# A change to a kernel

A Trainium2 kernel in raw Bass. Each change is traced through the code before it is run; then its result is given, and at the end why.

## The inputs

From the reference program:

~~~python
D_MODEL = 1024
BATCH = 1
SEQ = 1024
DEPTH = 1
POOL_WINDOWS = (2, 4, 8, 16)
N_POOL_GROUPS = len(POOL_WINDOWS)
POOL_WIDTH = D_MODEL
POOL_GROUP = POOL_WIDTH // N_POOL_GROUPS
HEAD_DIM = 64
N_Q_HEADS = D_MODEL // HEAD_DIM
N_KV_HEADS = 2
GQA_GROUP = N_Q_HEADS // N_KV_HEADS
WINDOW = 128
BLOCK = 128
ROPE_DIM = HEAD_DIM // 4
ROPE_THETA = 500000.0
Q_WIDTH = N_Q_HEADS * HEAD_DIM
KV_WIDTH = N_KV_HEADS * HEAD_DIM
D_FF = 2816
CONV_WIDTH = 3
EPS = 1e-6
IN_WIDTH = POOL_WIDTH + Q_WIDTH + 2 * KV_WIDTH + 2 * D_MODEL
DEPTH_2 = 2
CTX_LEN = 256
GRID_W = 64
Q_BLOCK = 128
ROPE_THETA_2 = 10000.0
NORM_EPS = 1e-6
N_MIXERS = 2
GQA_HEADS = 16
GQA_KV_HEADS = 4
GQA_GROUP_2 = GQA_HEADS // GQA_KV_HEADS
GQA_HEAD_DIM = 64
GQA_WIDTH = GQA_HEADS * GQA_HEAD_DIM
GQA_KV_WIDTH = GQA_KV_HEADS * GQA_HEAD_DIM
GQA_IN_COLS = 2 * GQA_KV_WIDTH + 2 * GQA_WIDTH
GQA_CTX_COLS = 2 * GQA_KV_WIDTH
MLA_HEADS = 16
MLA_NOPE = 64
MLA_ROPE = 32
MLA_V = 64
MLA_Q_LORA = 384
def setup_inputs(seed=0):
    out = dict(first_inputs(seed))
    for name, value in second_inputs(seed + 1).items():
        if name != "x":
            out[name + "_2"] = value
    return out
def setup_inputs(seed=0):
    import zlib
    import numpy as np
    out = dict(_drawn_inputs(seed))
    spreads = {}
    factors = {'b_gate': 2.956,
     'q_norm': 8.0,
     'k_norm': 8.0,
     'sinks': 8.0,
     'conv_b': 4.179,
     'ctx_2': 8.0,
     'c_ctx_2': 4.734,
     'l0_b_mod_2': 8.0,
     'l0_norm_2': 8.0,
     'l0_q_norm_2': 8.0,
     'l0_k_norm_2': 8.0,
     'l1_b_mod_2': 8.0,
     'l1_norm_2': 8.0,
     'l1_kv_a_norm_2': 8.0,
     'l1_q_a_norm_2': 8.0,
     'l1_w_q_b_2': 5.495,
     'l1_q_norm_2': 8.0,
     'l1_k_nope_norm_2': 8.0,
     'l1_k_rope_norm_2': 8.0}
    for name, (base, spread) in spreads.items():
        noise = np.random.default_rng([zlib.crc32(name.encode()), seed]).standard_normal(out[name].shape)
        drawn = base * np.exp(spread * noise) if base else spread * noise
        out[name] = __import__('jax').numpy.asarray(drawn.astype(out[name].dtype))
    for name, factor in factors.items():
        out[name] = (out[name] * factor).astype(out[name].dtype)
    return out
~~~

## The kernel

This version passes the check below. Parts that the changes do not touch are left out, as marked.

~~~python
from contextlib import ExitStack
import numpy as np
import concourse.bass as bass
from concourse import mybir
F32 = mybir.dt.float32
R32 = mybir.dt.float32r
I32 = mybir.dt.int32
ALU = mybir.AluOpType
ACT = mybir.ActivationFunctionType
AX = mybir.AxisListType
P = 128
D = 1024
# ... lines 13 to 58 left out
class Stream:
    def __init__(self, spec, p0, u0):
        self.name, self.array, self.first, self.panels, self.cols, upp = spec
        self.units_of = {"kv": [2, 8], "l0_v": [10, 0]}.get(self.name) or [upp] * self.panels
        self.upp = upp
        self.p0, self.u0 = p0, u0
        self.units = sum(self.units_of)
STREAMS = []
_p = _u = 0
for _spec in PLAN:
    STREAMS.append(Stream(_spec, _p, _u))
    _p += STREAMS[-1].panels
    _u += STREAMS[-1].units
STREAM = {s.name: s for s in STREAMS}
for _i, _s in enumerate(STREAMS):
    _s.next = STREAMS[_i + 1] if _i + 1 < len(STREAMS) else None
    _s.prev = STREAMS[_i - 1] if _i else None
SPLIT_CREDIT = 2
EVAC_CREDIT = 4
def mixed_program(nc, A, out):
    ctx = ExitStack()
    with ctx:
        counts = {}
        def sem(name):
            return ctx.enter_context(nc.semaphore(name))
        def dram(name, shape):
            return nc.dram_tensor(name, shape, F32, kind="Internal").ap()
        class Scope:
            def __init__(self):
                self.stack = ExitStack()
            def sb(self, name, shape, dt=F32):
                return self.stack.enter_context(nc.sbuf_tensor(name, shape, dt))
            def close(self):
                self.stack.close()
        base = Scope()
        X = base.sb("X", [P, KT, N])
        w_stage = [base.sb(f"w_stage{s}", [P, 1024]) for s in range(2)]
        w_hi = [base.sb(f"w_hi{s}", [P, 1024], R32) for s in range(2)]
        w_lo = [base.sb(f"w_lo{s}", [P, 1024], R32) for s in range(2)]
        VEC = base.sb("VEC", [P, NVEC])
        MOD = base.sb("MOD", [P, 48, 2])
        MOD_A = [base.sb(f"MOD_A{l}", [P, KT, 2]) for l in range(2)]
        ident = base.sb("ident", [P, P], R32)
        ident_f = base.sb("ident_f", [P, P])
        ones = base.sb("ones", [P, P], R32)
        blocks = base.sb("blocks", [P, P], R32)
        zero = base.sb("zero", [P, 1])
        cond_s = base.sb("cond_s", [P, KT, 2])
        PB = [ctx.enter_context(nc.psum_tensor(f"PB{b}", [P, C], F32)) for b in range(3)]
        PMX = ctx.enter_context(nc.psum_tensor("PMX", [P, 3 * C], F32))
        PD = [ctx.enter_context(nc.psum_tensor(f"PD{b}", [P, C], F32)) for b in range(2)]
        BANK = [PB[0][:, :], PB[1][:, :], PB[2][:, :], PMX[:, 0:C]]
        SIDE = [PD[0][:, :], PD[1][:, :]]
        def vec(name, k=0, rows=P):
            at = VEC_AT[name] + k
            return VEC[0:rows, at:at + 1]
        gate_d = dram("gate_d", (KT, P, N))
        qh_d, ql_d = dram("qh_d", ((HEADS + 1) * 96, N)), dram("ql_d", ((HEADS + 1) * 96, N))
        kh_d, kl_d = dram("kh_d", ((HEADS + 1) * 64, N)), dram("kl_d", ((HEADS + 1) * 64, N))
        krh_d, krl_d = dram("krh_d", (32, N)), dram("krl_d", (32, N))
        vh_d, vl_d = dram("vh_d", (N // P, P, 1088)), dram("vl_d", (N // P, P, 1088))
        w_loaded = [sem(f"w_loaded{s}") for s in range(2)]
        w_hi_done = sem("w_hi_done")
        w_split = sem("w_split")
        units_done = sem("units_done")
        unit_evac = sem("unit_evac")
        phase_end = sem("phase_end")
        vec_loaded = sem("vec_loaded")
        x_loaded = [sem(f"x_loaded{h}") for h in range(2)]
        ended = {}
        def end_phase(eng, name, wait=True):
            k = ended[name] = ended.get(name, 0) + 1
            eng.drain().then_inc(phase_end, 1)
            if not wait:
                return
            eng.wait_ge(phase_end, 4 * k)
        def pairs(eng, count, body):
            if count > 1:
                with eng.Fori(0, count - 1) as i:
                    body(i, False)
            body(count - 1, True)
        def panel_src(st, idx):
            return A[st.array][st.first + idx, :, :]
        def load_next(sp, st, i, last):
            for s in range(2):
                nxt, idx = (st.next, s) if last else (st, i * 2 + 2 + s)
                if nxt is None:
                    return
                sp.wait_ge(w_split, idx + (SPLIT_CREDIT + nxt.p0 - 1))
                sp.dma_start(w_stage[s][:, 0:nxt.cols], panel_src(nxt, idx)).then_inc(w_loaded[s], 16)
        def split_panel(pool, st, s, pair, used, idx):
            pool.wait_ge(w_loaded[s], pair * 16 + 16)
            if used is not None:
                pool.wait_ge(units_done, used)
            z = zero[:, 0:1].to_broadcast([P, st.cols])
            pool.tensor_tensor(w_hi[s][:, 0:st.cols], w_stage[s][:, 0:st.cols], z, ALU.add).then_inc(w_hi_done, 1)
            pool.wait_ge(w_hi_done, idx + (st.p0 + 1))
            pool.tensor_tensor(w_lo[s][:, 0:st.cols], w_stage[s][:, 0:st.cols],
                               w_hi[s][:, 0:st.cols].bitcast(F32), ALU.subtract).then_inc(w_split, 1)
        def split_stream(pool, st):
            def body(i, last):
                for s in range(2):
                    if not last:
                        split_panel(pool, st, s, i + (st.p0 // 2 + 1), i * (2 * st.upp) + (st.u0 + (s + 1) * st.upp),
                                    i * 2 + 2 + s)
                    elif st.next is not None:
                        done = st.u0 + sum(st.units_of[:st.panels - 1 + s])
                        split_panel(pool, st.next, s, st.next.p0 // 2, done, s)
            pairs(pool, st.panels // 2, body)
        def ring_sp(sp, st, beside=None):
            def body(i, last):
                if beside is not None:
                    beside(i)
                load_next(sp, st, i, last)
            pairs(sp, st.panels // 2, body)
        def split3(pe, ps, wh, wl, xh, xl, first, last):
            pe.matmul(ps, wh, xh, start=first, stop=False)
            pe.matmul(ps, wh, xl, start=False, stop=False)
            return pe.matmul(ps, wl, xh, start=False, stop=last)
        def unit_begin(pe, n, bank_lag):
            pe.wait_ge(unit_evac, n + (EVAC_CREDIT + 1 - bank_lag))
        def project(pe, st, chunks, HH, HL, banks, kt=KT, ready=None, beside=None):
            def body(i, last):
                for s in range(2):
                    pe.wait_ge(w_split, i * 2 + (SPLIT_CREDIT + st.p0 + s + 1))
                    for c, (o, n) in enumerate(chunks):
                        u = s * len(chunks) + c
                        unit_begin(pe, i * st.upp * 2 + (st.u0 + u), banks)
                        ps = BANK[u % banks][:, 0:n]
                        for k in range(kt):
                            if ready is not None and s == 0:
                                ready(c, k)
                            w = slice(k * P, (k + 1) * P)
                            mm = split3(pe, ps, w_hi[s][:, w], w_lo[s][:, w], HH[:, k, o:o + n], HL[:, k, o:o + n],
                                        k == 0, k == kt - 1)
                        mm.then_inc(units_done, 1)
                if beside is not None:
                    beside(i)
            pairs(pe, st.panels // 2, body)
        def add_residual(dve, st, chunks, banks, gate=None):
            U = 2 * len(chunks)
            dve.wait_ge(unit_evac, EVAC_CREDIT + st.u0)
            with dve.Fori(0, st.panels // 2) as i:
                for u in range(U):
                    s, c = divmod(u, len(chunks))
                    o, n = chunks[c]
                    dve.wait_ge(units_done, i * U + (st.u0 + u + 1))
                    x = X[:, bass.ds(i * 2 + s, 1), o:o + n].rearrange("p o n -> p (o n)")
                    ps = BANK[u % banks][:, 0:n]
                    if gate is None:
                        dve.tensor_tensor(x, ps, x, ALU.add).then_inc(unit_evac, 1)
                    else:
                        dve.scalar_tensor_tensor(out=x, in0=ps, scalar=gate(i * 2 + s, c), in1=x, op0=ALU.mult,
                                                 op1=ALU.add).then_inc(unit_evac, 1)
# ... lines 213 to 215 left out
        cond_ready = sem("cond_ready")
        const_ready = sem("const_ready")
# ... lines 218 to 233 left out
        def setup_dve(dve):
            dve.sem_inc(mod_read, 2)
            dve.sem_inc(unit_evac, EVAC_CREDIT)
# ... lines 237 to 245 left out
        mod_loaded = [sem(f"mod_loaded{s}") for s in range(2)]
        mod_done, mod_read, mod_params = sem("mod_done"), sem("mod_read"), sem("mod_params")
# ... lines 248 to 272 left out
        norm_sems = [sem(f"norm_{x}") for x in ("squares", "sum", "rsqrt", "scaled", "hi", "lo")]
# ... lines 274 to 361 left out
        corr_loaded = sem("corr_loaded")
        pool_pad = sem("pool_pad")
        pool_win = sem("pool_window")
        pool_res = sem("pool_result")
        pool_hi, pool_lo = sem("pool_hi_done"), sem("pool_lo_done")
# ... lines 367 to 371 left out
        def pool_pe(pe):
            for half in range(2):
# ... lines 374 to 377 left out
                for s in range(2):
                    pe.wait_ge(w_split, SPLIT_CREDIT + st.p0 + s + 1)
                    for m in range(2):
                        for c, (o, n) in enumerate(CHUNKS_X):
                            u = s * 4 + m * 2 + c
                            unit_begin(pe, st.u0 + u, 4)
# ... lines 384 to 388 left out
        def pool_act(act):
            for half in range(2):
                st = STREAM["u_" + "ab"[half]]
                for t in range(4):
# ... lines 393 to 395 left out
                    for c in range(2):
                        act.wait_ge(units_done, st.u0 + 2 * t + c + 1)
                        act.activation(UP[:, PAD + c * C:PAD + c * C + C], BANK[(2 * t + c) % 4], ACT.Copy)\
                           .then_inc(unit_evac, 1)
                    act.wait_ge(pool_res, j + 1)
                    if half:
                        act.wait_ge(units_done, STREAM["pool_a"].u0 + 8)
# ... lines 403 to 405 left out
                for u in range(8):
                    act.wait_ge(units_done, st.u0 + u + 1)
                    tile = half * 4 + u // 2
                    act.activation(MIX[:, tile, (u % 2) * C:(u % 2) * C + C], BANK[u % 4], ACT.Copy,
                                   scale=vec("pool_scale", tile)).then_inc(unit_evac, 1)
        def pool_dve(dve):
# ... lines 412 to 416 left out
            for j in range(8):
                g = j // 2
                u0 = STREAM["u_" + "ab"[j // 4]].u0 + 2 * (j % 4) + 2
                dve.wait_ge(unit_evac, EVAC_CREDIT + u0)
# ... lines 421 to 442 left out
        gate_used = sem("gate_used")
        gate_ready = sem("gate_ready")
        gate_stored = [sem(f"gate_stored{b}") for b in range(4)]
# ... lines 446 to 461 left out
        def gates_act(act):
            for part in range(2):
                st = STREAM[("gate_pool", "gate_attn")[part]]
                with act.Fori(0, 4) as i:
                    for u in range(4):
                        act.wait_ge(unit_evac, i * 4 + (EVAC_CREDIT + st.u0 + u + 1))
                        act.activation(G[u][:, :], G[u][:, :], ACT.Sigmoid).then_inc(gate_ready, 1)
        def gates_dve(dve):
# ... lines 470 to 472 left out
            def bias(i, u, part):
                st = STREAM[("gate_pool", "gate_attn")[part]]
                dve.wait_ge(units_done, i * 4 + (st.u0 + u + 1))
# ... lines 476 to 480 left out
                dve.tensor_scalar(G[u][:, :], BANK[u], VEC[:, bass.ds(i * 2 + at, 1)], None, ALU.add)\
                   .then_inc(unit_evac, 1)
# ... lines 483 to 500 left out
        head_sems = [sem(f"heads_{x}") for x in ("squares", "mean", "rsqrt", "link", "split", "stored0", "stored1")]
        heads_before = [0, 0]
        class Heads:
# ... lines 504 to 511 left out
            def act_raw(self, act, j, b, ps, n):
# ... lines 513 to 515 left out
                act.activation(self.b.ZG[b][0:r, 0:n], ps, ACT.Copy, scale=self.gain).then_inc(unit_evac, 1)
# ... lines 517 to 522 left out
            def dve_finish(self, dve, evac, j, b, o, n, pair):
# ... lines 524 to 530 left out
                dve.wait_ge(unit_evac, evac)
# ... lines 532 to 560 left out
        def body_units(st, chunks, per_panel=1):
            return [(s, m, c, o, n) for s in range(2) for m in range(per_panel) for c, (o, n) in enumerate(chunks)]
        def lagged(eng, st, U, begin, finish, finish_first=False):
# ... lines 564 to 572 left out
            pairs(eng, st.panels // 2, body)
        def heads_act(act, hd, st, chunks, banks, per_panel=1):
# ... lines 575 to 577 left out
            def begin(i, u):
                n = units[u][4]
                act.wait_ge(units_done, i * U + (st.u0 + u + 1))
                hd.act_raw(act, i * U + u, u % 2, BANK[u % banks][0:hd.rows, 0:n], n)
            lagged(act, st, U, begin, lambda i, u: hd.act_scale(act, i * U + u, u % 2, units[u][4]), finish_first=True)
        def heads_dve(dve, hd, st, chunks, per_panel=1):
# ... lines 584 to 586 left out
            def body(i, last):
                for u in range(U):
                    hd.dve_finish(dve, i * U + (EVAC_CREDIT + st.u0 + u + 1), i * U + u, u % 2, units[u][3], units[u][4],
                                  i * (U // 2) + u // 2)
            pairs(dve, st.panels // 2, body)
        def heads_pe(pe, hd, st, chunks, banks, HH, HL, kt=KT, per_panel=1, width=P, ready=None):
            units = body_units(st, chunks, per_panel)
            U = len(units)
            def products(i, u):
# ... lines 596 to 598 left out
                unit_begin(pe, i * U + (st.u0 + u), banks)
# ... lines 600 to 608 left out
        def heads_sp(sp, hd, st, chunks, stores, per_panel=1):
# ... lines 610 to 620 left out
        class Values:
            def __init__(self, name, scope, width):
# ... lines 623 to 625 left out
                self.hi, self.stored = sem(f"{name}_hi"), [sem(f"{name}_stored{b}") for b in range(2)]
            def units(self, tiles, panels):
                return [(s, t) for s in range(panels) for t in range(tiles)]
            def pe(self, pe, st, first, panels, tiles, u_first, HH, HL, kt, banks):
                for j, (s, t) in enumerate(self.units(tiles, panels)):
# ... lines 631 to 633 left out
                    unit_begin(pe, st.u0 + u_first + j, banks)
# ... lines 635 to 641 left out
            def act(self, act, st, panels, tiles, u_first, banks):
                for j, _ in enumerate(self.units(tiles, panels)):
                    act.wait_ge(units_done, st.u0 + u_first + j + 1)
# ... lines 645 to 647 left out
            def dve(self, dve, st, panels, tiles, u_first, banks):
                for j, _ in enumerate(self.units(tiles, panels)):
                    dve.wait_ge(self.hi, j + 1)
                    dve.tensor_tensor(self.VL[j % 2][:, :], BANK[(u_first + j) % banks][:, 0:self.width],
                                      self.VH[j % 2][:, :].bitcast(F32), ALU.subtract).then_inc(unit_evac, 1)
            def sp(self, sp, st, panels, tiles, u_first):
                for j, (s, t) in enumerate(self.units(tiles, panels)):
                    sp.wait_ge(unit_evac, EVAC_CREDIT + st.u0 + u_first + j + 1)
# ... lines 656 to 667 left out
        pos_loaded, rope_link, rope_sin = sem("pos_loaded"), sem("rope_link"), sem("rope_sin")
# ... lines 669 to 725 left out
        def kv1_pe(pe):
            st = STREAM["kv"]
            pe.wait_ge(w_split, SPLIT_CREDIT + st.p0 + 1)
            for c, (o, n) in enumerate(CHUNKS_X):
                unit_begin(pe, st.u0 + c, 4)
# ... lines 731 to 738 left out
        def kv1_act(act):
            st = STREAM["kv"]
            for c, (o, n) in enumerate(CHUNKS_X):
                act.wait_ge(units_done, st.u0 + c + 1)
# ... lines 743 to 746 left out
        def kv1_dve(dve):
            st = STREAM["kv"]
            heads_k1.begin(dve)
            for c, (o, n) in enumerate(CHUNKS_X):
                heads_k1.dve_finish(dve, EVAC_CREDIT + st.u0 + c + 1, c, c, o, n, 0)
# ... lines 752 to 783 left out
        a1 = {x: sem("swa_" + x) for x in (
            "masks", "const", "kv", "max", "masked", "link", "mlink", "tlink", "diag", "bcast", "row", "sinks", "scores", "exp", "hi",
            "lo", "pv", "den", "rden", "fin")}
        a1_q = [sem(f"swa_q_loaded{q}") for q in range(2)]
        a1_g = [sem(f"swa_g_loaded{q}") for q in range(2)]
        CR_SCORES, CR_FIN, CR_LO, CR_PV, CR_EXP, CR_MASKED, CR_BC, CR_ROW, CR_DEN = 16, 8, 4, 4, 2, 2, 2, 2, 4
        def swa_bodies(eng, body):
            for g in range(2):
                with eng.Fori(0, 2) as i:
# ... lines 793 to 1003 left out
        class MixSplit:
            def __init__(self, name, scope, src, n):
# ... lines 1006 to 1008 left out
                self.hi, self.lo = sem(f"{name}_hi_done"), sem(f"{name}_lo_done")
# ... lines 1010 to 1035 left out
        conv_pad, conv_step, silu_done, hidden = sem("conv_pad"), sem("conv_step"), sem("silu_done"), sem("hidden")
# ... lines 1037 to 1045 left out
            for g, (f0, nf) in enumerate(FFN_GROUPS):
                project(pe, STREAM[f"up{g}"], CHUNKS_X, FH, FL, 4, ready=norm2.ready(pe) if g == 0 else None,
                        beside=lambda i: mods_pe(pe, i + MOD_PAIRS[g]))
                project(pe, STREAM[f"down{g}"], CHUNKS_X, HIDH, HIDL, 4, kt=nf,
                        ready=lambda c, k: pe.wait_ge(hidden, CR_HID + 3 * (f0 + k + 1)))
                if g < 2:
                    mods_pe(pe, MOD_PAIRS[g] + 6)
        def ffn_act(act):
            act.wait_ge(conv_pad, 2)
            for g, (f0, nf) in enumerate(FFN_GROUPS):
                st = STREAM[f"up{g}"]
                act.wait_ge(unit_evac, EVAC_CREDIT + st.u0)
                with act.Fori(0, nf) as i:
                    for u in range(4):
                        s, c = divmod(u, 2)
                        act.wait_ge(units_done, i * 4 + (st.u0 + u + 1))
                        if c == 0:
                            act.wait_ge(conv_step, i * 6 + (6 * f0 + 3 * s + 3))
                        act.activation(CU[s][:, 2 + c * C:2 + c * C + C], BANK[u], ACT.Copy).then_inc(unit_evac, 1)
                        if u == 2:
                            act.wait_ge(conv_step, i * 6 + (6 * f0 + CR_CONV + 3))
                            act.activation(CY[0][:, :], CY[0][:, :], ACT.Silu).then_inc(silu_done, 1)
        def ffn_dve(dve):
            for s in range(2):
                dve.memset(CU[s][:, 0:2], 0.0).then_inc(conv_pad, 1)
            dve.sem_inc(conv_step, CR_CONV)
            dve.sem_inc(hidden, CR_HID)
            for g, (f0, nf) in enumerate(FFN_GROUPS):
                st = STREAM[f"up{g}"]
                with dve.Fori(0, nf) as i:
                    for s in range(2):
                        dve.wait_ge(unit_evac, i * 4 + (EVAC_CREDIT + st.u0 + 2 * s + 2))
                        dve.wait_ge(hidden, i * 3 + (3 * f0 + CR_HID))
                        at, col = VEC_AT["conv_w"], s * FT + f0
                        y = CY[s][:, :]
                        def w(j):
                            return VEC[:, bass.ds(i + (at + j * 2 * FT + col), 1)]
                        dve.tensor_scalar(y, CU[s][:, 2:2 + S], w(2), VEC[:, bass.ds(i + (VEC_AT["conv_b"] + col), 1)],
                                          ALU.mult, ALU.add).then_inc(conv_step, 1)
                        for j in (1, 0):
                            dve.wait_ge(conv_step, i * 6 + (6 * f0 + CR_CONV + 3 * s + 2 - j))
                            dve.scalar_tensor_tensor(out=y, in0=CU[s][:, j:j + S], scalar=w(j), in1=y,
                                                     op0=ALU.mult, op1=ALU.add).then_inc(conv_step, 1)
                    dve.wait_ge(conv_step, i * 6 + (6 * f0 + CR_CONV + 6))
                    dve.wait_ge(silu_done, i + (f0 + 1))
                    h, l = [t[:, bass.ds(i, 1), :].rearrange("p o n -> p (o n)") for t in (HIDH, HIDL)]
                    dve.tensor_tensor(h, CY[0][:, :], CY[1][:, :], ALU.mult).then_inc(hidden, 1)
                    dve.wait_ge(hidden, i * 3 + (3 * f0 + CR_HID + 1))
                    dve.tensor_tensor(CY[1][:, :], CY[0][:, :], CY[1][:, :], ALU.mult).then_inc(hidden, 1)
                    dve.wait_ge(hidden, i * 3 + (3 * f0 + CR_HID + 2))
                    dve.tensor_tensor(l, CY[1][:, :], h.bitcast(F32), ALU.subtract).then_inc(hidden, 1)
                    mods_dve(dve, i + MOD_PAIRS[g])
                add_residual(dve, STREAM[f"down{g}"], CHUNKS_X, 4)
                if g < 2:
                    mods_dve(dve, MOD_PAIRS[g] + 6)
            mods_finish(dve)
        class SiluGates:
            def __init__(self, name, scope, st, chunks, banks):
                self.st, self.chunks, self.banks = st, chunks, banks
                self.U = 2 * len(chunks)
# ... lines 1106 to 1111 stand in the diff
                    act.sem_inc(self.stored[u], 16)
                with act.Fori(0, self.st.panels // 2) as i:
                    for u in range(self.U):
                        n = self.chunks[u % len(self.chunks)][1]
                        act.wait_ge(units_done, i * self.U + (self.st.u0 + u + 1))
                        act.wait_ge(self.stored[u], i * 16 + 16)
                        act.activation(self.G[u][:, 0:n], BANK[u % self.banks][:, 0:n], ACT.Silu).then_inc(unit_evac, 1)
            def sp(self, sp):
                def body(i, last):
                    load_next(sp, self.st, i, last)
                    for u in range(self.U):
                        s, c = divmod(u, len(self.chunks))
                        o, n = self.chunks[c]
                        sp.wait_ge(unit_evac, i * self.U + (EVAC_CREDIT + self.st.u0 + u + 1))
                        sp.dma_start(gate_d[bass.ds(i * 2 + s, 1), :, o:o + n].rearrange("o p n -> (o p) n"),
                                     self.G[u][:, 0:n]).then_inc(self.stored[u], 16)
                pairs(sp, self.st.panels // 2, body)
                for u in range(self.U):
                    sp.wait_ge(self.stored[u], 16 * (self.st.panels // 2 + 1))
        CR_PV2, CR_SC, CR_B, CR_E, CR_ROW2, CR_R, CR_N, CR_FIN2 = 4, 1, 2, 2, 1, 1, 2, 1
        class Attention:
            LAG = 3
            def __init__(self, name, scope, chunks, keys, scale, layout, mix):
                self.name, self.chunks, self.keys, self.scale, self.mix = name, chunks, keys, scale, mix
                self.mla = layout == "mla"
                kr, qr = ((97, 96), (97, 96)) if self.mla else ((P, 65), (P, 65))
                self.row = 96 if self.mla else 64
                self.K = [[scope.sb(f"{name}_k{a}{q}", [kr[a], N], R32) for a in range(2)] for q in range(2)]
                self.Q = [[scope.sb(f"{name}_q{a}{q}", [qr[a], chunks[-1][0] + chunks[-1][1]], R32) for a in range(2)] for q in range(2)]
                self.V = [[scope.sb(f"{name}_v{a}{q}", [P, N // P, P], R32) for a in range(2)] for q in range(2)]
                self.G = scope.sb(f"{name}_gate", [P, chunks[-1][0] + chunks[-1][1]])
                self.PF = [scope.sb(f"{name}_pf{b}", [P, C]) for b in range(4)]
                self.PH = [scope.sb(f"{name}_ph{b}", [P, C], R32) for b in range(4)]
                self.PL = [scope.sb(f"{name}_pl{b}", [P, C], R32) for b in range(4)]
                self.D = [scope.sb(f"{name}_d{b}", [P, 4, P], R32) for b in range(2)]
                self.M = [scope.sb(f"{name}_m{b}", [P, 4]) for b in range(2)]
                self.dim = 96 if self.mla else 64
                self.nq = chunks[-1][0] + chunks[-1][1]
                self.load_inc = 16 * (6 if self.mla else 8)
                self.const_n = 6 + (64 if self.mla else 0)
                self.RD = scope.sb(f"{name}_rd", [64, C])
                self.T = scope.sb(f"{name}_t", [P, C])
                self.loaded = [sem(f"{name}_loaded{q}") for q in range(2)]
                self.gate_loaded = sem(f"{name}_gate_loaded")
                (self.const, self.max, self.red, self.diag, self.bcast, self.row_done, self.scores, self.exp, self.hi,
                 self.lo_pool, self.lo_dve, self.pv, self.rden, self.norm, self.fin) = [sem(f"{name}_{x}") for x in (
                     "const", "max", "red", "diag", "bcast", "row", "scores", "exp", "hi", "lo_pool", "lo_dve", "pv",
                     "rden", "norm", "fin")]
                self.S = [PB[0], PB[1]]
                self.BC = PB[2]
                self.O = [PD[0], PD[1]]
                self.steps = [(q, c, t, x == 0, x == len(keys[c]) - 1) for q in range(2) for c in range(len(chunks))
                              for x, t in enumerate(keys[c])]
                self.SB = len(self.steps)
                self.NC = len(chunks)
                if self.mla:
                    plan = [(2 * t, "max", (0, 1), t) for t in range(4)] + [(9, "bcast", (0, 1), 0)]
                    plan += [(10 + 2 * t, "max", (1, 0), t) for t in range(4)] + [(19, "bcast", (1, 0), 0)]
                else:
                    plan = [(2 * t, "max", (0, 1), t) for t in range(4)] + [(9, "bcast", (0, 1), 0)]
# ... lines 1172 to 1189 left out
            def run(self, eng, step, finish):
# ... lines 1191 to 1197 left out
                pairs(eng, HEADS // 2, body)
            def wait_lo(self, eng, i, k):
# ... lines 1200 to 1204 left out
                eng.wait_ge(self.lo_dve if mine else self.lo_pool, i * n + (b * n + count))
# ... lines 1206 to 1342 left out
            def low(self, eng, i, k):
                n = self.chunks[self.steps[k][1]][1]
                eng.wait_ge(self.hi, i * self.SB + (k + 1))
                eng.tensor_tensor(self.PL[k % 4][:, 0:n], self.PF[k % 4][:, 0:n], self.PH[k % 4][:, 0:n].bitcast(F32),
# ... lines 1347 to 1391 left out
                    maxima(0, 0, t, 0, t)
                diag(0, 0, 0, 3)
                def step(i, k, last):
                    for kind, q, c, t, g, tile, over in self.tasks(k, last):
                        if kind == "max":
                            maxima(i, c, t, g, tile)
                            if t == self.chunks[c][1] // P - 1:
                                diag(i, c, g, tile)
                    if k and self.dve_lo(k - 1):
                        self.low(dve, i, k - 1)
                self.run(dve, step, lambda i, k: final(i, k) if self.steps[k][4] else None)
        def modulated(l):
            return (lambda k, c: MOD_A[l][:, k, c // 2:c // 2 + 1],
                    lambda k, c: MOD[:, 24 * l + k, c // 2:c // 2 + 1])
        lay0 = Scope()
        LH = lay0.sb("l0_hi", [P, KT, N], R32)
        LL = lay0.sb("l0_lo", [P, KT, N], R32)
        tmp = Scope()
        l0norm = Norm("l0norm", tmp, CHUNKS_ALL, *modulated(0), LH, LL)
        tmp.close()
        TAB0 = [lay0.sb(f"l0_table{t}", [P, N]) for t in range(2)]
        tables_loaded = sem("tables_loaded")
        tmp = Scope()
        hb0 = HeadBuffers("heads0", tmp)
        MASK_GQA = [r ^ 16 for r in range(32)]
        heads_q0 = Heads(24, hb0, P, 64, vec("l0_q_gain"), blocks[:, :], TAB0, MASK_GQA)
        heads_k0 = Heads(6, hb0, P, 64, vec("l0_k_gain"), blocks[:, :], TAB0, MASK_GQA)
        tmp.close()
        tmp = Scope()
        values0 = Values("l0v", tmp, 256)
        gates0 = SiluGates("l0_gate", tmp, STREAM["l0_g"], CHUNKS_ALL, 3)
        tmp.close()
        lay0.close()
        def l0q_sp(sp):
            for t in range(2):
                sp.dma_start(TAB0[t][:, :], A["tables"][t, :, :]).then_inc(tables_loaded, 16)
            heads_sp(sp, heads_q0, STREAM["l0_q"], CHUNKS_ALL,
                     lambda i, s, m, o, n: (slice(0, P), rows_of(qh_d, i * 256 + s * P, P, o, n),
                                            rows_of(ql_d, i * 256 + s * P, P, o, n)))
        def l0q_pe(pe):
            heads_pe(pe, heads_q0, STREAM["l0_q"], CHUNKS_ALL, 3, LH, LL, ready=l0norm.ready(pe))
        def l0q_act(act):
            heads_act(act, heads_q0, STREAM["l0_q"], CHUNKS_ALL, 3)
        def l0q_dve(dve):
            dve.wait_ge(tables_loaded, 32)
            heads_dve(dve, heads_q0, STREAM["l0_q"], CHUNKS_ALL)
        def l0k_sp(sp):
            heads_sp(sp, heads_k0, STREAM["l0_k"], CHUNKS_ALL,
                     lambda i, s, m, o, n: (slice(0, P), rows_of(kh_d, s * P, P, o, n), rows_of(kl_d, s * P, P, o, n)))
        def l0k_pe(pe):
            heads_pe(pe, heads_k0, STREAM["l0_k"], CHUNKS_ALL, 3, LH, LL)
        def l0k_act(act):
            heads_act(act, heads_k0, STREAM["l0_k"], CHUNKS_ALL, 3)
        def l0k_dve(dve):
            heads_dve(dve, heads_k0, STREAM["l0_k"], CHUNKS_ALL)
        NT = N // P
        def l0v_sp(sp):
            load_next(sp, STREAM["l0_v"], 0, True)
            values0.sp(sp, STREAM["l0_v"], 1, NT, 0)
# ... lines 1451 to 1456 stand in the diff
                for k in range(KT):
                    w = slice(k % 4 * 256, k % 4 * 256 + 256)
                    mm = split3(pe, BANK[t % 4][:, 0:256], LH[:, k, tok], LL[:, k, tok], w_hi[k // 4][:, w],
                                w_lo[k // 4][:, w], k == 0, k == KT - 1)
                mm.then_inc(units_done, 1)
        def l0v_act(act):
            values0.act(act, STREAM["l0_v"], 1, NT, 0, 4)
        def l0v_dve(dve):
            values0.dve(dve, STREAM["l0_v"], 1, NT, 0, 4)
        mix0 = Scope()
        MIX0 = mix0.sb("MIX0", [P, KT, N])
        tmp = Scope()
        gqa = Attention("gqa", tmp, CHUNKS_ALL, (range(NT), range(NT), range(S // P, NT)), 64 ** -0.5, "gqa", MIX0)
        tmp.close()
        tmp = Scope()
        split_l0 = MixSplit("mix_l0", tmp, MIX0, N)
        tmp.close()
        mix0.close()
        def l0_gate(n, c):
            return MOD[:, :, c // 2:c // 2 + 1][:, bass.ds(n + 16, 1), :].rearrange("p o n -> p (o n)")
        lora = Scope()
        RAW = lora.sb("lora_raw", [P, 6, N])
        tmp = Scope()
        EH = tmp.sb("l1_hi", [P, KT, N], R32)
        EL = tmp.sb("l1_lo", [P, KT, N], R32)
        tmp2 = Scope()
        l1norm = Norm("l1norm", tmp2, CHUNKS_ALL, *modulated(1), EH, EL)
        tmp2.close()
        tmp2 = Scope()
        gates1 = SiluGates("l1_gate", tmp2, STREAM["l1_g"], CHUNKS_X, 4)
        tmp2.close()
        tmp.close()
        KVH, KVL = [lora.sb(f"kva_{x}", [P, 2, N], R32) for x in ("hi", "lo")]
        QAH, QAL = [lora.sb(f"qa_{x}", [P, 3, S], R32) for x in ("hi", "lo")]
        TAB1 = [lora.sb(f"l1_table{t}", [P, N]) for t in range(2)]
        tables1_loaded, kr_link, kr_stored = sem("tables1_loaded"), sem("kr_link"), sem("kr_stored")
        tmp = Scope()
        KRH, KRL = [tmp.sb(f"kr_{x}", [P, 1, N], R32) for x in ("hi", "lo")]
        KRY, KRS = [tmp.sb(f"kr_{x}", [P, N]) for x in ("y", "swapped")]
        tmp2 = Scope()
        no_shift = lambda k, c: zero[:, :]
        norm_kv = Norm("norm_kv", tmp2, CHUNKS_ALL, lambda k, c: vec("l1_kv_gain", k), no_shift, KVH, KVL, RAW, 0, 2, 2 * P)
        tmp2.close()
        tmp2 = Scope()
        norm_qa = Norm("norm_qa", tmp2, CHUNKS_X, lambda k, c: vec("l1_qa_gain", k), no_shift, QAH, QAL, RAW, 3, 3, 3 * P)
        tmp2.close()
        tmp2 = Scope()
        norm_kr = Norm("norm_kr", tmp2, CHUNKS_ALL, lambda k, c: vec("l1_kr_gain"), no_shift, KRH, KRL, RAW, 2, 1, P)
        tmp2.close()
        tmp.close()
        MASK_MLA = [r ^ 8 for r in range(32)]
        tmp = Scope()
        hb1 = HeadBuffers("heads_l1", tmp)
        heads_kn = Heads(24, hb1, P, 64, vec("l1_kn_gain"), blocks[:, :], None, None)
        heads_ql = Heads(32, hb1, 96, 96, vec("l1_q_gain", rows=96), ones[0:96, 0:96], TAB1, MASK_MLA)
        values_l1 = Values("l1v", tmp, C)
        tmp.close()
        lora.close()
        def l1a_pe(pe):
            project(pe, STREAM["l1_a"], CHUNKS_ALL, EH, EL, 3, ready=l1norm.ready(pe))
        def l1a_act(act):
            for u in range(18):
                t, c = divmod(u, 3)
                o, n = CHUNKS_ALL[c]
                act.wait_ge(units_done, STREAM["l1_a"].u0 + u + 1)
                act.activation(RAW[:, t, o:o + n], BANK[c][:, 0:n], ACT.Copy).then_inc(unit_evac, 1)
# ... lines 1523 to 1584 left out
        out_stored = sem("out_stored")
        def l1_gate(n, c):
            return MOD[:, :, 0:1][:, bass.ds(n + 40, 1), :].rearrange("p o n -> p (o n)")
        def store_out(sp):
            st = STREAM["l1_out"]
            def body(i, last):
                load_next(sp, st, i, last)
                for u in range(4):
                    s, c = divmod(u, 2)
                    sp.wait_ge(unit_evac, i * 4 + (EVAC_CREDIT + st.u0 + u + 1))
# ... lines 1595 to 1721 left out
            end_phase(dve, "dve")
            gates_dve(dve)
            end_phase(dve, "dve")
            rope1_dve(dve)
            end_phase(dve, "dve")
            heads_dve(dve, heads_q1, STREAM["q"], CHUNKS_X)
            end_phase(dve, "dve")
            kv1_dve(dve)
            end_phase(dve, "dve")
            swa_dve(dve)
            end_phase(dve, "dve")
            split1.dve(dve)
            add_residual(dve, STREAM["out"], CHUNKS_X, 4)
            end_phase(dve, "dve")
            norm2.dve(dve)
            end_phase(dve, "dve")
            ffn_dve(dve)
            end_phase(dve, "dve")
            l0norm.dve(dve)
            end_phase(dve, "dve")
            l0q_dve(dve)
            end_phase(dve, "dve")
            l0k_dve(dve)
            end_phase(dve, "dve")
            l0v_dve(dve)
            end_phase(dve, "dve")
            end_phase(dve, "dve")
            gqa.dve(dve)
            end_phase(dve, "dve")
            split_l0.dve(dve)
            add_residual(dve, STREAM["l0_out"], CHUNKS_ALL, 3, gate=l0_gate)
            end_phase(dve, "dve")
            l1norm.dve(dve)
            end_phase(dve, "dve")
            end_phase(dve, "dve")
            end_phase(dve, "dve")
            norm_kv.dve(dve)
            end_phase(dve, "dve")
            norm_qa.dve(dve)
            end_phase(dve, "dve")
            norm_kr.dve(dve)
            rotate_kr(dve)
            end_phase(dve, "dve")
            l1kn_dve(dve)
            end_phase(dve, "dve")
            l1v_dve(dve)
            end_phase(dve, "dve")
            l1q_dve(dve)
            end_phase(dve, "dve")
            mla.dve(dve)
            end_phase(dve, "dve")
            split_l1.dve(dve)
            add_residual(dve, STREAM["l1_out"], CHUNKS_X, 4, gate=l1_gate)
        @block.tensor
        def _(pe):
            setup_pe(pe)
            end_phase(pe, "pe")
            norm1.pe(pe)
            end_phase(pe, "pe", wait=False)
# ... lines 1781 to 1790 stand in the diff
            end_phase(pe, "pe")
            split1.pe(pe, STREAM["out"], CHUNKS_X, 4)
            end_phase(pe, "pe")
            norm2.pe(pe)
            end_phase(pe, "pe", wait=False)
            ffn_pe(pe)
            end_phase(pe, "pe")
# ... lines 1798 to 1808 stand in the diff
            end_phase(pe, "pe")
            split_l0.pe(pe, STREAM["l0_out"], CHUNKS_ALL, 3)
            end_phase(pe, "pe")
# ... lines 1812 to 1830 stand in the diff
            end_phase(pe, "pe")
            split_l1.pe(pe, STREAM["l1_out"], CHUNKS_X, 4)
        @block.gpsimd
        def _(pool):
            setup_pool(pool)
            for name in ("u_a", "pool_a", "u_b", "pool_b", "gate_pool", "gate_attn", "q", "kv",):
                split_stream(pool, STREAM[name])
            pool.wait_ge(phase_end, 4 * 7)
            swa_pool(pool)
            for name in ("out", "up0", "down0", "up1", "down1", "up2", "down2", "up3", "down3", "l0_q", "l0_k", "l0_v", "l0_g",):
                split_stream(pool, STREAM[name])
            pool.wait_ge(phase_end, 4 * 16)
            gqa.pool(pool)
            for name in ("l0_out", "l1_a", "l1_g", "l1_kn", "l1_v", "l1_q",):
                split_stream(pool, STREAM[name])
            pool.wait_ge(phase_end, 4 * 27)
            mla.pool(pool)
            for name in ("l1_out",):
                split_stream(pool, STREAM[name])
def _panels(w, width, kt=None):
    k, m = w.shape
    return np.ascontiguousarray(w.reshape(k // P, P, m // width, width).transpose(2, 1, 0, 3)).reshape(m // width, P, -1)
def _columns(v):
    return v.reshape(-1, P).T
def _tokens(a):
    return a.T.reshape(KT, P, -1).transpose(1, 0, 2)
def _axial(rot):
    axis = rot // 2
    inv = np.power(np.float32(10000.0), -np.arange(0, axis, 2, dtype=np.float32) / np.float32(axis)).astype(np.float32)
    row = np.repeat(np.arange(S // 64, dtype=np.float32), 64)
    col = np.tile(np.arange(64, dtype=np.float32), S // 64)
    r, c = inv[:, None] * row[None], inv[:, None] * col[None]
    cos = np.concatenate([np.cos(r), np.cos(r), np.cos(c), np.cos(c)])
    sin = np.concatenate([-np.sin(r), np.sin(r), -np.sin(c), np.sin(c)])
    ones, zeros = np.ones((rot, CTX)), np.zeros((rot, CTX))
    return np.concatenate([cos, ones], 1).astype(np.float32), np.concatenate([sin, zeros], 1).astype(np.float32)
def _constants():
    c = np.zeros((P, NCONST), np.float32)
    c[:, 0:P] = np.eye(P)
    c[:, P:2 * P] = 1.0
    c[0:64, 2 * P:2 * P + 64] = 1.0
    c[64:, 2 * P + 64:3 * P] = 1.0
    k, q = np.arange(P)[:, None], np.arange(P)[None, :]
    same, nxt = np.where(k <= q, 0.0, MASKED), np.where(k > q, 0.0, MASKED)
    m = CONST_AT["mask_t"]
    for h in range(2):
        c[:, m + 256 * h:m + 256 * h + P] = same
        c[:, m + 256 * h + P:m + 256 * h + 2 * P] = nxt
    m = CONST_AT["mask_q"]
    c[:, m:m + P] = nxt.T
    c[:, m + P:m + 2 * P] = same.T
    m = CONST_AT["corr"]
    t = np.arange(PAD)
    for g, w in enumerate(WINDOWS):
        c[:, m + g * PAD:m + (g + 1) * PAD] = w / np.minimum(t + 1, w)
    return c
def _tables():
    cos_a, sin_a = _axial(64)
    cos_b, sin_b = _axial(32)
    t = np.zeros((4, P, N), np.float32)
    t[0], t[1] = np.concatenate([cos_a, cos_a]), np.concatenate([sin_a, sin_a])
    t[2] = np.concatenate([np.ones((64, N), np.float32), cos_b, cos_b])
    t[3] = np.concatenate([np.zeros((64, N), np.float32), sin_b, sin_b])
    return t
def _layout(a):
    p = np.arange(P) % 64
    inv = np.where(p < 16, np.float32(500000.0) ** (-(2.0 * (p % 8)) / 16.0), 0.0).astype(np.float32)
    sign = np.where(p < 8, -1.0, np.where(p < 16, 1.0, 0.0)).astype(np.float32)
    two = lambda v: np.concatenate([v, v])[:, None]
    vecs = {
        "attn_norm": _columns(a["attn_norm"][0]), "ffn_norm": _columns(a["ffn_norm"][0]),
        "pool_scale": _columns(a["pool_scale"][0]), "b_gate": _columns(a["b_gate"][0]),
        "q_gain": two(a["q_norm"][0]), "k_gain": two(a["k_norm"][0]),
        "sinks": np.broadcast_to(a["sinks"][0][None], (P, HEADS)),
        "conv_w": _columns(a["conv_w"][0]), "conv_b": _columns(a["conv_b"][0]),
        "l0_norm": _columns(a["l0_norm_2"]), "l1_norm": _columns(a["l1_norm_2"]),
        "b_mod": np.concatenate([_columns(a["l0_b_mod_2"]), _columns(a["l1_b_mod_2"])], 1),
        "l0_q_gain": two(a["l0_q_norm_2"]), "l0_k_gain": two(a["l0_k_norm_2"]),
        "l1_kv_gain": _columns(a["l1_kv_a_norm_2"]), "l1_qa_gain": _columns(a["l1_q_a_norm_2"]),
# ... lines 1910 to 1961 left out
~~~

## The check

Each version is built for the chip and then run in the instruction-level simulator with its race detector on. The run must end, and the outputs must be finite and agree with the reference within bounds. A version can fail by a data race, a semaphore race, a deadlock, NaN or inf, wrong values, a read of memory that it has not written, or a refusal by the build. The simulator fills memory that was never written with NaN and refuses most reads of bytes that still belong to an earlier tile.

## Change 1, to the kernel above

~~~diff
--- before.py
+++ after.py
@@ -1106,6 +1106,7 @@
                 self.G = [scope.sb(f"{name}{u}", [P, C]) for u in range(self.U)]
                 self.stored = [sem(f"{name}_stored{u}") for u in range(self.U)]
             def pe(self, pe, HH, HL):
+                pe.wait_ge(unit_evac, EVAC_CREDIT + self.st.u0)
                 project(pe, self.st, self.chunks, HH, HL, self.banks)
             def act(self, act):
                 for u in range(self.U):
@@ -1451,6 +1452,7 @@
         def l0v_pe(pe):
             st = STREAM["l0_v"]
             pe.wait_ge(w_split, SPLIT_CREDIT + st.p0 + 2)
+            pe.wait_ge(unit_evac, EVAC_CREDIT + st.u0)
             for t in range(NT):
                 unit_begin(pe, st.u0 + t, 4)
                 tok = slice(t * P, (t + 1) * P)
@@ -1781,10 +1783,10 @@
             pool_pe(pe)
             end_phase(pe, "pe")
             gates_pe(pe)
-            end_phase(pe, "pe")
-            end_phase(pe, "pe")
+            end_phase(pe, "pe", wait=False)
+            end_phase(pe, "pe", wait=False)
             heads_pe(pe, heads_q1, STREAM["q"], CHUNKS_X, 4, HH, HL)
-            end_phase(pe, "pe")
+            end_phase(pe, "pe", wait=False)
             kv1_pe(pe)
             end_phase(pe, "pe")
             swa_pe(pe)
@@ -1798,11 +1800,11 @@
             l0norm.pe(pe)
             end_phase(pe, "pe", wait=False)
             l0q_pe(pe)
-            end_phase(pe, "pe")
+            end_phase(pe, "pe", wait=False)
             l0k_pe(pe)
-            end_phase(pe, "pe")
+            end_phase(pe, "pe", wait=False)
             l0v_pe(pe)
-            end_phase(pe, "pe")
+            end_phase(pe, "pe", wait=False)
             gates0.pe(pe, LH, LL)
             end_phase(pe, "pe")
             gqa.pe(pe)
@@ -1812,19 +1814,19 @@
             l1norm.pe(pe)
             end_phase(pe, "pe", wait=False)
             l1a_pe(pe)
-            end_phase(pe, "pe")
+            end_phase(pe, "pe", wait=False)
             gates1.pe(pe, EH, EL)
-            end_phase(pe, "pe")
+            end_phase(pe, "pe", wait=False)
             norm_kv.pe(pe)
-            end_phase(pe, "pe")
+            end_phase(pe, "pe", wait=False)
             norm_qa.pe(pe)
-            end_phase(pe, "pe")
+            end_phase(pe, "pe", wait=False)
             norm_kr.pe(pe)
-            end_phase(pe, "pe")
+            end_phase(pe, "pe", wait=False)
             l1kn_pe(pe)
-            end_phase(pe, "pe")
+            end_phase(pe, "pe", wait=False)
             l1v_pe(pe)
-            end_phase(pe, "pe")
+            end_phase(pe, "pe", wait=False)
             l1q_pe(pe)
             end_phase(pe, "pe")
             mla.pe(pe)
~~~

### Trace

1. Hunks in order.
- `SiluGates.pe` gains `pe.wait_ge(unit_evac, EVAC_CREDIT + self.st.u0)` before `project`. It touches `unit_evac` and BANK[0..3], for `l0_g` and `l1_g`.
- `l0v_pe` gains the same wait before the four-bank loop.
- PE block, first part: the end after `gates_pe`, the bare end next to it (the rope phase) and the end after `heads_pe` take `wait=False`. The end after `kv1_pe` still waits.
- PE block, l0: the ends after `l0q_pe`, `l0k_pe` and `l0v_pe` take `wait=False`. The end after `gates0.pe` waits.
- PE block, l1: the ends after `l1a_pe`, `gates1.pe`, the three small norms, `l1kn_pe` and `l1v_pe` take `wait=False`. The end after `l1q_pe` waits.
- No buffer, shape or operand changes. The semaphores involved are `phase_end` and `unit_evac`.

2. Added wait in `l0v_pe`. `setup_dve` gives `unit_evac` 4 credits. At `EVAC_CREDIT + st.u0` = 4 + u0, all u0 earlier units have been evacuated. Does it hang? It needs only evacuations of earlier units, whose PE work has already been issued on the same queue. ACT evacuates the `l0_k` units in `act_raw` after `units_done`. It closes. Its purpose also holds: the rotation changes from three banks to four, and `unit_begin` with lag 4 waits for n + 1, which alone would leave the last three units' banks open.

3. Added wait in `SiluGates.pe`. For `l0_g` the rotation goes from 4 banks to 3. `unit_begin(…, 3)` waits for n + 2, meaning units up to n-3 are gone. With every earlier unit gone at entry, any bank is free. For `l1_g` the rotation goes from 3 to 4, with the same result. No cycle: `l1a_act` evacuates all 18 units on its own `units_done` waits.

4. PSUM inside the q stream. `gate_attn` and `q` both use four banks. PE unit n waits for `unit_evac` >= n + 1, which is 4 credits plus n-3 units, so unit n-4 has left the same bank provided u0 is aligned to 4. Gates have 4 units per pair and 4 pairs per part, 16 units each, and `q` has 4 units per pair. The rotation continues, and PE running early into `q` overwrites no unread bank by these lines.

5. Now the barrier itself:
`eng.drain().then_inc(phase_end, 1)`, then `if not wait: return`, then `eng.wait_ge(phase_end, 4 * k)`.
One semaphore sums PE, ACT, DVE and SP. Value 4k means "all four ended phase k" only if no engine has added its (k+1)th increment before every engine has added its kth. With all engines waiting, this holds.

6. The passing code already has `wait=False` after `norm1.pe`. Numbering ends: setup 1, norm1 2, pool 3, gates 4, rope 5, q 6, kv 7; `pool.wait_ge(phase_end, 4 * 7)` before `swa_pool` agrees. After norm1, PE may have 2 increments while it runs the pool phase. Can its third precede another engine's second? `pool_pe` has 16 units per half, and unit 4 of a half needs evacuation of unit 0 of that half, made by `pool_act` in phase 3. ACT reaches it only past its wait for 8. With PE having given only 2, value 8 needs 2 from each engine. So the third increment comes after every second one, and the passing code is sound because PE work dependent on the next phase lies between the two increments.

7. Same test after `gates_pe`. Its next lines are now
`end_phase(pe, "pe", wait=False)`
`end_phase(pe, "pe", wait=False)`.
PE drains and adds its 4th, drains again and adds its 5th, with no wait and no matmul between. Nothing ties the 5th to another engine's 4th.

8. Values at the gates barrier. SP, ACT and DVE each wait for `phase_end` >= 16. Take PE 5, SP 4, ACT 4, DVE 3: the sum is 16, so ACT and SP pass while DVE has not ended the gates phase. Is this reachable? The last `gate_attn` unit: PE raises `units_done`, DVE adds the bias and raises `unit_evac`, then ACT does the Sigmoid and raises `gate_ready`. PE's two drains need only its own last matmul, so both increments can be made before DVE finishes that bias. ACT ends after its last Sigmoid. Whatever DVE still does afterwards is in the left-out lines 483 to 500; its drain and 4th increment are in any case not required by the value 16. Likewise PE 5, ACT 3, SP 4, DVE 4 meets it for DVE. The same wait can therefore be met by different sets of increments.

9. Could another wait restore the order? The only tie that once held PE at this point was its own `wait_ge(phase_end, 16)`, which was removed. `add_residual` and similar `unit_evac` waits sit elsewhere. PE's later `unit_begin` in `q` comes after the 5th increment, so it is too late. Whether rope buffers overlay G or MIX cannot be told, as those lines are left out; a data race there stays possible but unproven. The count fault stands without it.

10. Remaining places, briefly. q to kv: `q` contains many units needing evacuation in its own phase, and `kv` has 10, so later increments are tied to ACT's progress; yet that progress itself now rests on the weakened gate and rope barriers. `l0_k` has 6 units over 3 banks; unit 5 needs unit 2 evacuated in the phase, so that one is tied. `l0_v` has NT = 10 units over 4 banks: tied, as is `l0_g`. Between the small norms, PE's operands come from other engines in the same phase, though the bodies are left out. Only the empty rope phase has nothing between increments.

11. Deadlock check: removing waits and keeping every increment leaves totals at 4 per phase, so Pool's 28, 64 and 108 are still reached. No hang.

12. Weighing: the bank waits hold, and the first fault met is in `phase_end` at 16, where PE's 5th increment can stand in for DVE's or ACT's 4th. That is a wait satisfiable by different increments, structural on every schedule. A data race in the rope phase would be a consequence coming after it. The forecast is a semaphore race.

Verdict before the run: it fails with a semaphore race (chance of passing: 13 in 100).

### Result

The version failed with a semaphore race.

~~~text
SemaphoreRace: SP (I-228) increments semaphore 106:phase_end from 16 to 17 and is not ordered after Activation (I-2200)'s wait for it >= 16, which can be met by PE (I-11924) (incremented it to 13), PE (I-11925) (incremented it to 14), DVE (I-6414) (incremented it to 15) and also by PE (I-11924) (incremented it to 13), DVE (I-6414) (incremented it to 15) and this update: on hardware the wait may pass after either.
~~~

## Trying a fix

Steps 7 and 8 found it. PE's I-11924 and I-11925, making 13 and 14, are evidently its fourth and fifth increments; they help meet Activation's 16, while SP's I-228 makes 17. PE must wait between them, after `gates_pe`; other printed unwaited ends have dependent work between.

~~~diff
--- before.py
+++ after.py
@@ -1784,5 +1784,5 @@
             end_phase(pe, "pe")
             gates_pe(pe)
-            end_phase(pe, "pe", wait=False)
+            end_phase(pe, "pe")
             end_phase(pe, "pe", wait=False)
             heads_pe(pe, heads_q1, STREAM["q"], CHUNKS_X, 4, HH, HL)
~~~

PE's fifth increment now follows its wait for 16, so only four fourth increments can meet that value. Its sixth follows evacuations that ACT makes past 20, and the later unwaited ends are tied likewise by evacuations or, likely, squares. Totals stay four per phase, so no deadlock arises. The risk is a bank or count fault in the left-out bodies of the norms, `l1v_pe` or `l1q_pe`, which the first failure could have hidden. Chance of passing: 82 in 100.

The patched version passed the check.

The run confirms that a waited gates end removes the reported race; it was not run on a chip. The patch cures the fault and gives up one line: PE no longer enters `q` before the gates phase has ended.

"PE must wait between them" is too strong: a separate semaphore for PE's ends would also serve. "dependent work between" guessed at the left-out norm bodies and at the left-out lines of `kv1_pe`, `l1kn_pe`, `l1v_pe` and `l1q_pe`. No other printed place has adjacent unwaited ends.

## Why change 1 failed

`phase_end` is one sum, so `4 * k` means that every engine has ended phase k only while no engine can add its next increment before all have added the current one. This follows from `end_phase` and the message. Before the change, PE's own wait for 16 after `gates_pe` kept its 5th increment behind every 4th.

On a chip the barrier really can open before SP has ended its phase. Whether bytes are then spoiled depends on lines of those phases that are left out, so harm is unclear.

The trace in hindsight. The forecast was right, and steps 7 and 8 decided it. Step 8's first example leaves DVE missing; the run names SP, which the same arithmetic covers (PE 5, ACT 4, DVE 4, SP 3).

Step 10's "Only the empty rope phase has nothing between increments" holds for the printed calls: no other pair of unwaited PE increments is adjacent. The print cannot show that `norm_kv.pe`, `norm_qa.pe` and `norm_kr.pe` tie PE to the other engines, since their bodies are left out; the patched version keeps those ends unwaited and passes.

The failing run did not settle step 4's bank order or step 9's doubt about overlaid buffers. The patched version's pass shows no fault in the bank order in the simulator. As PE waits again before the rope phase, that pass says little about what the early barrier could have spoiled in overlaid buffers.

To carry over. When one engine stops waiting at a barrier that counts all engines on one semaphore, check at each such place whether that engine can add its next increment before every other engine has added the current one, above all where its phase is empty.
